# A change to a kernel

A Trainium2 kernel in raw Bass. Each change is traced through the code before it is run; then its result is given, and at the end why.

## The inputs

From the reference program:

~~~python
D_MODEL = 1024
BATCH = 1
SEQ = 512
DEPTH = 2
PLE_DIM = 256
HEAD_DIM = 64
ROPE_THETA = 10000.0
Q_BLOCK = 128
NEG = -1e30
BIG = 1e30
EPS = 1e-6
H_A = 8
W_A = H_A * HEAD_DIM
FORGET_BIAS_MEAN = 4.0
H_B = 8
G_B = 2
W_B = H_B * HEAD_DIM
KV_B = G_B * HEAD_DIM
L_CMP = 32
CMP_STRIDE = 16
CMP_HIDDEN = 256
L_SEL = 64
TOP_N = 16
SEL_Q_BLOCK = 64
WINDOW = 512
H_C = 4
DH_C = HEAD_DIM
W_C = H_C * 2 * DH_C
N_BRANCH = 3
SPLIT_SIZES = (W_A, W_A, W_A, H_A, W_A,
               W_B, KV_B, KV_B, KV_B, KV_B, KV_B, KV_B, 3 * H_B, W_B,
               2 * H_C * DH_C, 2 * H_C * DH_C, W_C, W_C,
               N_BRANCH * D_MODEL)
N_IN = sum(SPLIT_SIZES)
kernel_name = 'hybrid_fox_nsa_diff_gated_merge'
_drawn_inputs = setup_inputs
def setup_inputs(seed: int = 0) -> dict:
    key = jax.random.key(seed)
    ks = jax.random.split(key, 24)
    f32 = jnp.float32
    def nrm(k, shape, scale):
        return jax.random.normal(k, shape, f32) * scale
    x = nrm(ks[0], (BATCH, SEQ, D_MODEL), 1.0)
    p = nrm(ks[1], (DEPTH, BATCH, SEQ, PLE_DIM), 1.0)
    offset = jax.random.randint(ks[2], (BATCH, 1), 0, 1024, dtype=jnp.int32)
    positions = offset + jnp.arange(SEQ, dtype=jnp.int32)[None, :]
    return {
        'x': x,
        'p': p,
        'positions': positions,
        'norm_g': 1.0 + nrm(ks[3], (DEPTH, D_MODEL), 0.02),
        'w_in': nrm(ks[4], (DEPTH, D_MODEL, N_IN), D_MODEL ** -0.5),
        'b_forget': FORGET_BIAS_MEAN + nrm(ks[5], (DEPTH, H_A), 0.5),
        'cmp_pe_k': nrm(ks[6], (DEPTH, L_CMP, HEAD_DIM), 0.1),
        'cmp_w1_k': nrm(ks[7], (DEPTH, L_CMP * HEAD_DIM, CMP_HIDDEN), (L_CMP * HEAD_DIM) ** -0.5),
        'cmp_b1_k': nrm(ks[8], (DEPTH, CMP_HIDDEN), 0.01),
        'cmp_w2_k': nrm(ks[9], (DEPTH, CMP_HIDDEN, HEAD_DIM), CMP_HIDDEN ** -0.5),
        'cmp_pe_v': nrm(ks[10], (DEPTH, L_CMP, HEAD_DIM), 0.1),
        'cmp_w1_v': nrm(ks[11], (DEPTH, L_CMP * HEAD_DIM, CMP_HIDDEN), (L_CMP * HEAD_DIM) ** -0.5),
        'cmp_b1_v': nrm(ks[12], (DEPTH, CMP_HIDDEN), 0.01),
        'cmp_w2_v': nrm(ks[13], (DEPTH, CMP_HIDDEN, HEAD_DIM), CMP_HIDDEN ** -0.5),
        'diff_lam': nrm(ks[14], (DEPTH, 4, DH_C), 0.1),
        'diff_subln_g': 1.0 + nrm(ks[15], (DEPTH, 2 * DH_C), 0.02),
        'w_br_a': nrm(ks[16], (DEPTH, W_A, D_MODEL), W_A ** -0.5),
        'w_br_b': nrm(ks[17], (DEPTH, W_B, D_MODEL), W_B ** -0.5),
        'w_br_c': nrm(ks[18], (DEPTH, W_C, D_MODEL), W_C ** -0.5),
        'w_out': nrm(ks[19], (DEPTH, D_MODEL, D_MODEL), D_MODEL ** -0.5),
        'w_ple': nrm(ks[20], (DEPTH, PLE_DIM, D_MODEL), PLE_DIM ** -0.5),
        'w_ple_gate': nrm(ks[21], (DEPTH, D_MODEL, D_MODEL), D_MODEL ** -0.5),
        'final_g': 1.0 + nrm(ks[22], (D_MODEL,), 0.02),
    }
def setup_inputs(seed=0):
    import zlib
    import numpy as np
    out = dict(_drawn_inputs(seed))
    spreads = {}
    factors = {'norm_g': 4.647,
     'b_forget': 2.827,
     'cmp_pe_k': 8.0,
     'cmp_w1_k': 3.285,
     'cmp_b1_k': 8.0,
     'cmp_w2_k': 3.374,
     'cmp_pe_v': 4.86,
     'cmp_b1_v': 23.221,
     'diff_subln_g': 8.0,
     'final_g': 7.97}
    for name, (base, spread) in spreads.items():
        noise = np.random.default_rng([zlib.crc32(name.encode()), seed]).standard_normal(out[name].shape)
        drawn = base * np.exp(spread * noise) if base else spread * noise
        out[name] = __import__('jax').numpy.asarray(drawn.astype(out[name].dtype))
    for name, factor in factors.items():
        out[name] = (out[name] * factor).astype(out[name].dtype)
    return out
~~~

## The kernel

This version passes the check below. Parts that the changes do not touch are left out, as marked.

~~~python
from contextlib import ExitStack
import numpy as np
import concourse.bass as bass
from concourse import mybir
ALU = mybir.AluOpType
ACT = mybir.ActivationFunctionType
AX = mybir.AxisListType
F32 = mybir.dt.float32
F32R = mybir.dt.float32r
BF16 = mybir.dt.bfloat16
I32 = mybir.dt.int32
P = 128
HD = 64
# ... lines 14 to 23 left out
RAW = 4
SPL = 2
NP_ = 4
# ... lines 27 to 32 left out
    return "ABC"[u // 4]
def dense_tiles():
    st = {-1: [("va", 0), ("va", 1), ("va", 2), ("va", 3), ("fg", 0), ("qa", 0), ("ka", 0), ("qa", 1)]}
# ... lines 36 to 42 stand in the diff
    st[7] = [("qc", 0), ("zb", 3), ("kc", 0), ("mga", 6), ("bra", 6), ("mga", 7), ("bra", 7)]
    st[8] = [("qc", 1), ("mgb", 0), ("kc", 1), ("zc", 0), ("brb", 0), ("mgb", 1), ("brb", 1)]
    st[9] = [("qc", 2), ("mgb", 2), ("kc", 2), ("zc", 1), ("brb", 2), ("mgb", 3), ("brb", 3)]
    st[10] = [("qc", 3), ("mgb", 4), ("kc", 3), ("zc", 2), ("brb", 4), ("mgb", 5), ("brb", 5)]
    st[11] = [("mgb", 6), ("brb", 6), ("mgb", 7), ("brb", 7), ("zc", 3), ("mgc", 0), ("mgc", 1)]
    return st
KT = {"bra": 4, "brb": 4, "brc": 4, "ple": 2}
ROTATED = ("qb", "ksb", "kwb", "qc", "kc")
# ... lines 51 to 56 left out
    return 4 if kind in ("w1k", "w1v") else kt(kind)
def evac_first(tiles, t):
    return tiles[t][0] in ROTATED + VALUES and t + 1 < len(tiles) and kt(tiles[t + 1][0]) == 8 \
        and tiles[t + 1][0] not in ("w1k", "w1v")
class Count:
    def __init__(self):
        self.order = {}
    def add(self, key):
        assert key not in self.order, key
        self.order[key] = len(self.order) + 1
    def after(self, key):
        return self.order[key]
    def __len__(self):
        return len(self.order)
def make_schedule(NQ):
    stages = dense_tiles()
    tiles = []
# ... lines 74 to 92 left out
    follow = []
# ... lines 94 to 102 left out
    def emit_group(g):
        t, k = g
        items.append(("mm", t, k))
        kind = tiles[t][0]
        step_follow()
        if k == steps(kind) - 1:
            items.append(("end", t))
# ... lines 110 to 115 stand in the diff
                follow.extend([[3, ("lf1", t)], [7, ("gates", t)], [9, ("lf2", t)]])
            if kind == "brb" and tiles[t][1] == 7:
                for u in range(8, 11):
                    follow.append([1 + u - 8, ("YS", u)])
            if kind in ("kcb", "vcb"):
                follow.extend([[1, ("half", t)], [2, ("flat", t)], [5, ("flatlo", t)]])
            if kind == "w1k" and tiles[t][1] == 3:
                follow.extend([[12, ("ht", t)], [16, ("kcmp", t)]])
            if kind == "w1v" and tiles[t][1] == 3:
# ... lines 125 to 131 left out
    for s in range(UNITS):
        groups = list(dense_groups(s))
        rs = [r for r, x in enumerate(rows) if x[0] == s]
# ... lines 135 to 137 left out
        for t, _ in groups:
# ... lines 139 to 209 left out
def hybrid_trunk(nc, x, p, positions, norm_g, w_in, b_forget, cmp_pe_k, cmp_w1_k, cmp_b1_k, cmp_w2_k,
                 cmp_pe_v, cmp_w1_v, cmp_b1_v, cmp_w2_v, diff_lam, diff_subln_g,
                 w_br_a, w_br_b, w_br_c, w_out, w_ple, w_ple_gate, final_g, rope_consts, layer_consts, out):
    _, S, D = x.shape
# ... lines 214 to 220 left out
    tiles, rows, prob_rows, items = make_schedule(NQ)
# ... lines 222 to 224 left out
    T3 = T2 + 2 * NM
    assert NM % 4 == 0
# ... lines 227 to 233 stand in the diff
            kind, n, _ = tiles[it[1]]
            if kind in ACT_EVAC:
                act_evac.add(it[1])
            if kind in DVE_EVAC:
                dve_evac.add(it[1])
            if kind in ROTATED:
# ... lines 240 to 247 stand in the diff
            (pt_act if it[1] % 2 and branch(prob_rows[it[1]][0]) == "B" else pt_dve).add(it[1])
        elif it[0] == "YS":
            ysplit.add(it[1])
    DA0 = NM
    rows_before = {}
    for r, x_ in enumerate(rows):
        rows_before.setdefault(x_[0], r)
    th_slot, n_th = {}, 0
    for t, (kind, n, _) in enumerate(tiles):
        if kind in ("fg", "za", "zb", "zc", "mga", "mgb", "mgc"):
# ... lines 258 to 263 left out
    for k, x_ in enumerate(prob_rows):
# ... lines 265 to 273 left out
    def sources(L, kind, n):
# ... lines 275 to 278 left out
        if kind in ("qb", "zb"):
            return [(slice(0, P), slice(HD * g, HD * g + HD), w_cols(L, w_in, COL[kind] + 256 * g + HD * n, HD, 8))
                    for g in range(2)]
        if kind in ("w1k", "w1v"):
            w = cmp_w1_k if kind == "w1k" else cmp_w1_v
            src = w[bass.ds(L, 1), n * 512:(n + 1) * 512, :]
            return [(slice(0, P), slice(0, HIDDEN), src.rearrange("a (k p) n -> p (a k) n", p=P))]
        if kind in ("mga", "mgb", "mgc"):
# ... lines 287 to 291 left out
        if kind in ("bra", "brc"):
# ... lines 293 to 301 left out
    for t, (kind, n, _) in enumerate(tiles):
# ... lines 303 to 305 left out
    with ctx:
        def sb(name, shape, dt=F32):
            return ctx.enter_context(nc.sbuf_tensor(name, shape, dt))
# ... lines 309 to 311 left out
        def sem(name):
            s = ctx.enter_context(nc.semaphore(name))
            sems.append(s)
            return s
        xT = sb("xT", [P, NM, S])
        acc = sb("acc", [P, NM, S])
        h_hi = sb("h_hi", [P, NM, S], F32R)
        h_lo = sb("h_lo", [P, NM, S], F32R)
# ... lines 320 to 333 stand in the diff
        x1_lo = part(NM, NM).rearrange("p (m s) -> p m s", m=NM)
        y_hi = sb("y_hi", [P, 4, S], F32R)
        y_lo = sb("y_lo", [P, 4, S], F32R)
        y_f = sb("y_f", [P, 4, S])
        v_ac = sb("v_ac", [P, NQ, 512])
        v_b = sb("v_b", [P, NQ, 256])
        probs = sb("probs", [P, NP_, S])
        pT = sb("pT", [P, 2, S])
        zs = sb("zs", [P, S])
        th = sb("th", [P, 2, S])
# ... lines 344 to 352 stand in the diff
        ssum = zs
        ident = sb("ident", [P, P])
        ones = sb("ones", [P, 1])
        maskb = sb("maskb", [P, S], BF16)
        cmask = sb("cmask", [P, NQ, C32])
        self_ = sb("self_", [P, 8])
        selr = sb("selr", [P, 8], F32R)
        ck = sb("ck", [P, S], F32R)
        par = sb("par", [P, PAR])
        nrm = sb("nrm", [P, 5, NQ])
        w2k = y_f[:, 1, 128:384].rearrange("p (a c) -> p a c", a=2)
        w2v = y_f[:, 1, 384:512].rearrange("p (a c) -> p a c", a=2)
        bfor = sb("bfor", [8, 1])
        lconst = sb("lconst", [P, 2])
        rconst = sb("rconst", [P, 2])
        lams = sb("lams", [P, 8])
        gsc = sb("gsc", [P, 1])
# ... lines 370 to 375 stand in the diff
        pcT = sb("pcT", [P, 2, P])
        cmx = sb("cmx", [P, 2 * NQ])
        nmax = sb("nmax", [P, 8])
        sums = sb("sums", [P, 2, NQ, 6])
# ... lines 380 to 386 stand in the diff
        msq = sb("msq", [P, 4, NQ])
        halfs = sb("halfs", [P, NQ])
        sqj = cs_[:].rearrange("p i h c -> p (i h c)")[:, 0:P]
        lamr = tmp[:, 0:4 * HD]
        hacc = tmp[0:2 * C32, 0:HIDDEN]
        b1 = {"w1k": qf[0:2 * C32, 0:HIDDEN], "w1v": pcT[0:2 * C32].rearrange("p g q -> p (g q)")}
# ... lines 393 to 396 left out
        Sc = [bank("S0"), bank("S1")]
# ... lines 398 to 401 left out
        def f(ap):
            return ap.bitcast(F32)
        i_ld, i_const, i_pe, i_dve, i_act = (sem(n) for n in ("i_ld", "i_const", "i_pe", "i_dve", "i_act"))
# ... lines 405 to 411 left out
        tile_of = {x_[:2]: t for t, x_ in enumerate(tiles)}
        names = ("par2_ld h_hi_s h_lo_s act_hi dve_lo pe_dense act_evac dve_evac dve_chain sw_ld pool_rot dve_rm "
# ... lines 414 to 421 stand in the diff
        o_xg, o_tr, o_ev, o_nrm, o_sum, o_ms, o_pow, o_new, o_sd, o_sa = (sem(n) for n in (
            "o_xg", "o_tr", "o_ev", "o_nrm", "o_sum", "o_ms", "o_pow", "o_new", "o_sd", "o_sa"))
# ... lines 424 to 430 left out
        def pt_wait(M, eng, k):
# ... lines 432 to 453 left out
            return ("gate", "ple")[(t - T2) % 2]
        def landed_at(t):
# ... lines 456 to 468 stand in the diff
                rows_ = [(norm_g.rearrange("a (m p) -> (a m) p", p=P), 0, PAR_PK),
                         (cmp_pe_k.rearrange("a (m two) d -> (a m) (two d)", two=2), PAR_PK, 16 * DEPTH),
# ... lines 471 to 473 left out
                def x_part(j):
                    cols = slice(j * D // XQ, (j + 1) * D // XQ)
                    sp.dma_start(x_tok[:, :, cols], x.rearrange("a (t p) d -> p (a t) d", p=P)[:, :, cols]).then_inc(i_x[j], 16)
                x_part(0)
                for src, r, n in rows_:
                    sp.dma_start(prow[r:r + n, :], src).then_inc(i_par, 16)
                for L in range(DEPTH):
                    M, raw_ld = MM[L], raw_lds[L]
                    def load(L, kind, n, t):
                        for ps, cs, src in sources(L, kind, n):
                            width = HIDDEN if kind in ("w1k", "w1v") else P
                            dst = raw[ps, ring(L, t, RAW), 0:kt(kind) * P].rearrange("p (k n) -> p k n", n=width)[:, :, cs]
# ... lines 486 to 522 left out
                    for dst, src in small:
                        sp.dma_start(dst, src).then_inc(M["par2_ld"], 16)
                    for t in range(RAW, 6):
                        static_load(t)
                    for it in items:
                        if it[0] == "end" and tiles[it[1]][0] in ROTATED:
                            n = rots.after(it[1])
# ... lines 530 to 540 stand in the diff
                        static_load(t)
                for i in range(NQ):
                    sp.wait_ge(o_sa if i % 2 else o_sd, i // 2 + 1)
                    sp.dma_start(out.rearrange("a (t p) d -> p (a t) d", p=P)[:, i, :], x_tok[:, i, :]).then_inc(o_st[i % 2], 16)
                for j in range(2):
                    sp.wait_ge(o_st[j], 32)
            @block.gpsimd
            def _(pool):
                pool.memset(ident[:], 0.0).then_inc(i_const, 1)
                pool.wait_ge(i_const, 1)
                pool.affine_select(out=ident[:], in_=ident[:], compare_op=ALU.not_equal, fill=1.0, base=0,
                                   pattern=[[-1, P]], channel_multiplier=1).then_inc(i_const, 1)
                pool.memset(ones[:], 1.0).then_inc(i_const, 1)
                pool.memset(maskb[:], 0.0).then_inc(i_const, 1)
                pool.memset(cmask[:], 0.0).then_inc(i_const, 1)
# ... lines 556 to 563 stand in the diff
                                   pattern=[[P, NQ], [-CS, C32]], channel_multiplier=1).then_inc(i_const, 1)
# ... lines 565 to 571 stand in the diff
                    pool.memset(flat, 0.0).then_inc(M["zero_s"], 1)
                    pool.wait_ge(M["nm_s"], L + 1)
                    pool.tensor_tensor(nrm[:, 2, :], nrm[:, 1, :], halfs[:], ALU.pow).then_inc(M["npow_s"], 1)
                    for it in items:
                        if it[0] == "swap":
                            n = rots.after(it[1])
# ... lines 578 to 589 stand in the diff
                    pool.wait_ge(M["dve_merge"], 1)
                    pool.memset(ssum[:], 0.0).then_inc(M["pool_sum"], 1)
                    for m in range(NM - last):
# ... lines 593 to 598 left out
            def _(pe):
                pe.wait_ge(i_const, 3)
# ... lines 601 to 614 left out
                for L in range(DEPTH):
# ... lines 616 to 619 left out
                    def dense(kind, t, k, step=None):
# ... lines 621 to 624 left out
                        last = k == kt(kind) - 1
# ... lines 626 to 632 left out
                    def hidden(n, t, k):
                        cs = slice(k * HIDDEN, (k + 1) * HIDDEN)
                        o = Dn[ring(L, t, 2)][:, 0:HIDDEN]
                        sl, m, last = ring(L, t, SPL), 4 * n + k, k == 3
# ... lines 637 to 660 left out
                    for it in items:
                        what = it[0]
                        if what == "mm":
                            t, k = it[1:]
                            kind, n, _ = tiles[t]
# ... lines 666 to 731 left out
                            pe.wait_ge(M["act_evac"], act_evac.after(tile_of[("qb", u - 4)]))
# ... lines 733 to 743 left out
                        elif what == "S":
                            r = it[1]
                            u, i, m, _ = rows[r]
                            b = u % 2
                            if i == 0:
                                if m == "a":
                                    pe.wait_ge(M["dve_evac"], dve_evac.after(tile_of[("ka", u)]))
# ... lines 751 to 777 stand in the diff
                            if m == "c":
                                pe.wait_ge(M["dve_comb"], NQ * (u - 8) + i + 1)
# ... lines 780 to 783 left out
                            src = probs[:, (r - 1 if m == "c" else r) % NP_, :]
# ... lines 785 to 787 left out
                        elif what == "V":
                            k = it[1]
                            u, i, m, h, r, last = prob_rows[k]
# ... lines 791 to 802 left out
                            else:
                                bi = 1 if m == "sel" else 2
                                c0 = (bi - 1) * P + HD * h
# ... lines 806 to 909 left out
            def _(act):
                A = act.activation
                act.wait_ge(i_const, 3)
                A(nrm[:, 3, 0:1], ones[:], ACT.Square).then_inc(i_act, 1)
                for L in range(DEPTH):
                    M, raw_ld, last_layer = MM[L], raw_lds[L], L == DEPTH - 1
                    def hi(t, i=None, k=8, parts=(0, 1)):
# ... lines 917 to 926 left out
                        for h in parts:
                            half = slice(h * n // 2, (h + 1) * n // 2)
# ... lines 929 to 953 left out
                    for it in items:
                        what = it[0]
                        if what == "mm" and it[1] == HEAD - 1:
                            k = it[2]
                            act.wait_ge(M["xn_s"], NM * L + k + 1)
                            if k < NM - 1:
                                act.wait_ge(M["va_step"], (NM - 1) * L + k + 1)
                            else:
                                act.wait_ge(M["pe_dense"], HEAD)
# ... lines 963 to 969 stand in the diff
                            kind, n, s = tiles[t]
                            D = Dn[ring(L, t, 2)]
# ... lines 972 to 974 left out
                            if kind in ACT_EVAC:
                                act.wait_ge(M["pe_dense"], t + 1)
                            if kind in ("fg", "za", "zb", "zc", "mga", "mgb", "mgc"):
                                c = len(th_free)
                                if c == 0:
                                    act.wait_ge(M["h2_lo_s"], NM * (L + 1))
# ... lines 981 to 987 left out
                                    th_free.append((M["dve_evac"], dve_evac.after(tile_of[("br" + kind[2], n)])))
                                else:
                                    th_free.append((M["dve_evac"], DE0 + n + 1))
                                A(th[:, c % 2, :], D[:], ACT.Tanh, scale=0.5).then_inc(M["act_evac"], 1)
                            if kind in ("qa", "ka"):
                                if n >= 2:
                                    act.wait_ge(M["pe_s"], rows_before[n - 1])
                                dst = (q_hi if kind == "qa" else k_hi)[n % 2]
                                A(dst, D[:], ACT.Copy, scale=QSCALE if kind == "qa" else 1.0).then_inc(M["act_evac"], 1)
# ... lines 997 to 1003 stand in the diff
                                dst = qf if kind == "qb" else rx
                                A(dst[:], D[:], ACT.Copy, scale=QSCALE if kind[0] == "q" else 1.0).then_inc(M["act_evac"], 1)
                            if kind in VALUES:
                                if last_vt is not None:
                                    act.wait_ge(M["pe_misc"], misc.after(("vt", last_vt)))
                                last_vt = t
                                A(vT, D[:], ACT.Copy).then_inc(M["act_evac"], 1)
                            if kind in ("w1k", "w1v") and n == 3:
                                act.wait_ge(M["dve_evac"], dve_evac.after(t))
                                A(hth, hacc, ACT.Tanh, scale=0.5).then_inc(M["act_hid"], 1)
                            if late_hi:
                                hi(t + 2)
                        elif what == "flat":
                            t = it[1]
                            act.wait_ge(M["dve_evac"], dve_evac.after(t))
                            if tiles[t][0] == "vcb":
                                act.wait_ge(M["pe_dense"], tile_of[("w1k", 3)] + 1)
                            A(flat_hi, flat, ACT.Copy).then_inc(M["act_flat"], 1)
                        elif what == "lf1":
                            act.wait_ge(M["lf_s"], L + 1)
                            A(lf[:, 2, :], lf[:, 1, :], ACT.Exp, scale=-1.0).then_inc(M["act_lf"], 1)
                            act.wait_ge(M["lam_s"], L + 1)
                            A(lams[:, 2:4], lams[:, 0:2], ACT.Exp).then_inc(M["act_lam"], 1)
                            act.wait_ge(M["act_lf"], 1)
                            A(lf[:, 3, :], lf[:, 2, :], ACT.Ln, bias=1.0).then_inc(M["act_lf"], 1)
# ... lines 1029 to 1039 stand in the diff
                                n = (i + 1) * P
                                c = {"a": 0, "c": 0, "sel": 2, "win": 4}[m] + h
                                act.wait_ge(M["dve_max"], r + 1)
                                A(probs[:, r % NP_, 0:n], probs[:, r % NP_, 0:n], ACT.Exp, scale=-1.0,
                                  bias=nmax[:, r % 8:r % 8 + 1], accum_out=sums[:, u % 2, i, c:c + 1]).then_inc(M["act_exp"], 1)
                        elif what == "T" and it[1] in pt_act.order:
                            copy_pt(M, act, it[1])
                        elif what == "cs":
                            act.wait_ge(M["cs_s"], it[1] - 3)
                            if it[1] > 4:
                                act.wait_ge(M["pe_misc"], misc.after(("ct", it[1] - 1)))
# ... lines 1051 to 1062 left out
                                act.wait_ge(M["pe_dense"], tile_of[(("bra", "brb")[u // 4 - 1], NM - 1)] + 1)
# ... lines 1064 to 1106 left out
                    def next_hi(t, parts):
# ... lines 1108 to 1110 left out
                        for h in parts:
                            half = slice(h * n // 2, (h + 1) * n // 2)
                            A(w_hi[:, ring(L + 1, t, SPL), half], raw[:, ring(L + 1, t, RAW), half], ACT.Copy).then_inc(MM[L + 1]["act_hi"], 1)
                    for m in range(NM):
# ... lines 1115 to 1122 left out
                        if not last_layer:
                            A(h_hi[:, m, :], xT[:, m, :], ACT.Copy, scale=gain(L + 1, m)).then_inc(MM[L + 1]["h_hi_s"], 1)
                        act.wait_ge(M["pool_sum"], max(m, 1))
                        A(probs[:, m % 2, :], xT[:, m, :], ACT.Square).then_inc(M["act_sq"], 1)
                        if last_layer:
                            if m >= 2:
                                act.wait_ge(o_tr, m - 1)
                            A(probs[:, 2 + m % 2, :], xT[:, m, :], ACT.Copy, scale=par[:, PAR_FIN + m:PAR_FIN + m + 1]).then_inc(o_xg, 1)
                act.wait_ge(o_new, 4)
                act.wait_ge(o_ev, NM)
                for i in range(1, NQ, 2):
# ... lines 1134 to 1140 stand in the diff
                    def link(ins):
                        nonlocal chained
                        chained += 1
                        ins.then_inc(M["dve_chain"], 1)
                        dve.wait_ge(M["dve_chain"], chained)
                    TT, STT, TS, RED = dve.tensor_tensor, dve.scalar_tensor_tensor, dve.tensor_scalar, dve.tensor_reduce
                    def lo(t, i=None, k=8):
                        sl, n = ring(L, t, SPL), (kt(kind_of(t)) if i is None else k) * P
                        for h, half in enumerate((slice(0, n // 2), slice(n // 2, n))):
                            dve.wait_ge(M["act_hi"], 2 * t + 1 + h if i is None else i * 8 + (2 * t + 1 + h))
                            TT(w_lo[:, sl, half], raw[:, ring(L, t, RAW), half], f(w_hi[:, sl, half]), ALU.subtract).then_inc(M["dve_lo"], 1)
# ... lines 1152 to 1191 left out
                    if L == 0:
# ... lines 1193 to 1196 left out
                        def angle_step(n):
# ... lines 1198 to 1205 left out
                            elif n == 2:
                                ins = TS(rs[:], rx[:], 1.0 / (2 * np.pi), MAGIC, ALU.mult, ALU.add)
                            elif n == 3:
                                ins = TS(rs[:], rs[:], MAGIC, None, ALU.subtract)
                            elif n < 7:
                                ins = STT(rx[:], rs[:], -(c1, c2, c3)[n - 4], rx[:], ALU.mult, ALU.add)
# ... lines 1212 to 1222 stand in the diff
                            ins.then_inc(i_ang, 1)
                    def blocks(t, g):
                        p0 = (PAR_PK if tiles[t][0] == "kcb" else PAR_PV) + 16 * L
                        tok = Dn[ring(L, t, 2)][HD * g:HD * g + HD, :].rearrange("p (c s) -> p s c", s=CS)
                        for par_ in range(2):
                            ps = slice(HD * par_, HD * par_ + HD)
# ... lines 1229 to 1234 left out
                    for it in items:
# ... lines 1236 to 1239 left out
                            dve.wait_ge(M["act_flat"], 1 if tiles[it[1]][0] == "kcb" else 2)
# ... lines 1241 to 1257 left out
                        elif what == "end":
# ... lines 1259 to 1269 left out
                            if kind == "fg":
                                dve.wait_ge(M["par2_ld"], 128)
                                TS(lf[:, 0, :], Db[0:8, :], bfor[:, 0:1], None, ALU.add).then_inc(done, 1)
                                dve.wait_ge(done, dve_evac.after(t))
                                link(TS(lf[:, 1, :], lf[:, 0, :], -1.0, None, ALU.mult))
                                TT(lf[:, 1, :], lf[:, 1, :], lf[:, 0, :], ALU.max).then_inc(M["lf_s"], 1)
                                lv = lamr.rearrange("p (a two d) -> p a two d", a=2, two=2)
                                link(TT(tmp[:, 2 * P:3 * P].rearrange("p (a d) -> p a d", a=2), lv[:, :, 0, :], lv[:, :, 1, :], ALU.mult))
                                RED(lams[:, 0:2], tmp[:, 2 * P:3 * P].rearrange("p (a d) -> p a d", a=2), AX.X, ALU.add).then_inc(M["lam_s"], 1)
                            elif kind in ("qa", "ka"):
                                src, dst = (q_hi, q_lo) if kind == "qa" else (k_hi, k_lo)
                                STT(dst[n % 2], Db[:], QSCALE if kind == "qa" else 1.0, f(src[n % 2]),
                                    ALU.mult, ALU.subtract).then_inc(done, 1)
# ... lines 1283 to 1294 stand in the diff
                                else:
                                    dve.wait_ge(M["zero_s"], L + 1)
                                blocks(t, 0)
                            elif kind in ("w1k", "w1v"):
                                if n == 0 and kind == "w1v":
                                    dve.wait_ge(M["pe_misc"], misc.after(("ht", tile_of[("w1k", 3)])))
                                if n:
                                    dve.wait_ge(done, dve_evac.after(tile_of[(kind, n - 1)]))
# ... lines 1303 to 1307 left out
                            elif kind in ("bra", "brb"):
                                first = kind == "bra"
                                dst = acc[:, n, :] if first else rt[:]
                                dve.wait_ge(M["act_evac"], act_evac.after(tile_of[("mg" + kind[2], n)]))
# ... lines 1312 to 1337 left out
                        elif what == "vt":
                            t = it[1]
                            kind, n, s = tiles[t]
                            dst = v_b[:, :, P * (kind == "vwb"):P * (kind == "vwb") + P] if kind[0:2] in ("vs", "vw") else v_ac[:, :, n * P:(n + 1) * P]
# ... lines 1342 to 1349 left out
                        elif what == "ht":
                            dve.wait_ge(M["pe_misc"], misc.after(it))
# ... lines 1352 to 1354 left out
                        elif what == "kcmp":
                            dve.wait_ge(M["pe_misc"], misc.after(it))
                            for g in range(2):
                                ps = slice(HD * g, HD * g + HD)
                                ins = TS(kcmpT[ps, C32 * g:C32 * g + C32], Mb[ps, C32 * g:C32 * g + C32], 0.5, None, ALU.mult)
# ... lines 1360 to 1379 stand in the diff
                                dve.wait_ge(M["pe_s"], r + 1)
                                if r >= 8:
# ... lines 1382 to 1384 left out
                                dve.tensor_tensor_reduce(probs[:, r % NP_, 0:n], Sc[r % 2][:, 0:n], maskb[:, S - n:S],
                                                         -1.0, 3.0e38, ALU.add, ALU.min,
                                                         nmax[:, r % 8:r % 8 + 1]).then_inc(M["dve_max"], 1)
                        elif what == "T" and it[1] in pt_dve.order:
                            copy_pt(M, dve, it[1])
                        elif what == "CB":
                            r = it[1]
                            u, i, _, _ = rows[r]
# ... lines 1393 to 1574 left out
def kernel(**inputs):
# ... lines 1576 to 1581 left out
    half = HD // 2
# ... lines 1583 to 1587 left out
    for name in _INS + ["rope_consts", "layer_consts"]:
# ... lines 1589 to 1591 left out
        args.append(nc.dram_tensor(f"in_{name}_dram", a.shape, _mybir.dt.from_np(a.dtype), kind="ExternalInput").ap())
    args.append(nc.dram_tensor("out_dram", inputs["x"].shape, F32, kind="ExternalOutput").ap())
# ... lines 1594 to 1596 left out
~~~

## The check

Each version is built for the chip and then run in the instruction-level simulator with its race detector on. The run must end, and the outputs must be finite and agree with the reference within bounds. A version can fail by a data race, a semaphore race, a deadlock, NaN or inf, wrong values, a read of memory that it has not written, or a refusal by the build. The simulator fills memory that was never written with NaN and refuses most reads of bytes that still belong to an earlier tile.

## Change 1, to the kernel above

~~~diff
--- before.py
+++ after.py
@@ -36,7 +36,7 @@
     st[0] = [("kcb", 0), ("ka", 1), ("za", 0), ("w1k", 0)]
     st[1] = [("qa", 2), ("ka", 2), ("w1k", 1), ("ksb", 0), ("w1k", 2), ("za", 1)]
     st[2] = [("qa", 3), ("w1k", 3), ("ka", 3), ("za", 2), ("vcb", 0)]
-    st[3] = [("qb", 0), ("w1v", 0), ("kwb", 0), ("w1v", 1), ("za", 3), ("w1v", 2), ("vsb", 0), ("w1v", 3), ("vwb", 0)]
+    st[3] = [("qb", 0), ("w1v", 0), ("vsb", 0), ("w1v", 1), ("kwb", 0), ("w1v", 2), ("za", 3), ("w1v", 3), ("vwb", 0)]
     st[4] = [("qb", 1), ("vc", 0), ("zb", 0), ("mga", 0), ("bra", 0), ("mga", 1), ("bra", 1)]
     st[5] = [("qb", 2), ("vc", 1), ("zb", 1), ("mga", 2), ("bra", 2), ("mga", 3), ("bra", 3)]
     st[6] = [("qb", 3), ("vc", 2), ("zb", 2), ("vc", 3), ("mga", 4), ("bra", 4), ("mga", 5), ("bra", 5)]
@@ -110,6 +110,7 @@
             if kind in ROTATED:
                 follow.append([8, ("swap", t)])
                 follow.append([11, ("rot", t)])
+                follow.append([17 if kind == "kwb" else 12, ("put", t)])
             if kind in VALUES:
                 follow.append([5, ("vt", t)])
             if kind == "fg":
@@ -227,7 +228,7 @@
     assert all(kind == "va" for kind, _, _ in tiles[:HEAD])
     PAR_PK, PAR_PV, PAR_SUB, PAR_FIN = NM * DEPTH, (NM + 16) * DEPTH, (NM + 32) * DEPTH, (NM + 33) * DEPTH
     PAR = PAR_FIN + NM
-    act_evac, dve_evac, rots, qk_ready, misc = Count(), Count(), Count(), Count(), Count()
+    act_evac, dve_evac, rots, placed, misc = Count(), Count(), Count(), Count(), Count()
     pt_act, pt_dve, ysplit, hids = Count(), Count(), Count(), Count()
     for it in items:
         if it[0] == "end":
@@ -240,8 +241,8 @@
                 rots.add(it[1])
             if kind in ("w1k", "w1v") and n == 3:
                 hids.add(kind)
-        elif it[0] == "rot":
-            qk_ready.add(tiles[it[1]][:2])
+        elif it[0] == "put":
+            placed.add(tiles[it[1]][:2])
         elif it[0] in ("vt", "gates", "ht", "kcmp", "vcmp", "cs", "ct", "Y"):
             misc.add(it)
         elif it[0] == "T":
@@ -320,14 +321,15 @@
         raw = sb("raw", [P, RAW, 8 * P])
         w_hi = sb("w_hi", [P, SPL, 8 * P], F32R)
         w_lo = sb("w_lo", [P, SPL, 8 * P], F32R)
-        at_arena = -(-nc.sbuf_base // 32) * 32
         arena = sb("arena", [P, 16 * S], F32R)
-        vbd = nc.alloc_sbuf_tensor_at("vbd", [P, 2, P], F32, offset=at_arena + 12 * S * 4)
         def part(n, k=1):
             return arena[:, n * S:(n + k) * S]
-        q_hi, q_lo = [part(0), part(1)], [part(2), part(3)]
-        k_hi, k_lo = [part(4), part(5)], [part(6), part(7)]
-        ks_hi, ks_lo, kw_hi, kw_lo = part(8), part(9), part(10), part(11)
+        def half(h):
+            return slice(HD * h, HD * h + HD)
+        q_hi, q_lo = [part(0), part(2)], [part(1), part(3)]
+        k_hi, k_lo = [part(4), part(6)], [part(5), part(7)]
+        q_st = [[part(2 * b + h) for h in range(2)] for b in range(2)]
+        KC, KS, KW = (4, 8), 8, 12
         flat_both = part(12, 4).rearrange("p (m c) -> p m c", m=16)
         flat_hi, flat_lo = flat_both[:, :, 0:2 * C32], flat_both[:, :, 2 * C32:4 * C32]
         x1_hi = part(0, NM).rearrange("p (m s) -> p m s", m=NM)
@@ -344,9 +346,8 @@
         vT = y_f[:, 3, :]
         qf = sb("qf", [P, S])
         rx = sb("rx", [P, S])
-        rs = sb("rs", [P, S])
-        rb = sb("rb", [P, S])
-        rc = sb("rc", [P, S])
+        rcs = sb("rcs", [P, 2 * S])
+        rc, rs = rcs[:, 0:S], rcs[:, S:2 * S]
         flat = v_b[:].rearrange("p i c -> p (i c)").rearrange("p (m c) -> p m c", m=16)
         cosT = sb("cosT", [P, S])
         sinT = sb("sinT", [P, S])
@@ -370,6 +371,7 @@
         gates = sb("gates", [P, NQ, 24])
         lf = probs[0:8]
         hid = y_f[:, 2, :].rearrange("p (a g b c) -> p a g b c", a=2, g=2, b=4)
+        vbd = sb("vbd", [P, 2, P])
         kcmpT = sb("kcmpT", [P, 2 * C32])
         cs_ = sb("cs_", [P, NQ, 2, C32])
         pc = cs_
@@ -380,7 +382,8 @@
         coef = sb("coef", [P, 2, 8])
         y_q = sb("y_q", [P, NQ, P])
         prow = y_q[0:PAR, 0, :]
-        diag = rb
+        diag = rs
+        new_hi, new_lo = rs[:].bitcast(F32R), rc[:].bitcast(F32R)
         xn = [probs[:, j, :] for j in range(NP_)] + [th[:, 0, :], th[:, 1, :], y_f[:, 0, :], y_f[:, 2, :]]
         rcol = nrm[:, 4, :]
         tmp = sb("tmp", [P, 384])
@@ -414,8 +417,8 @@
                  "dve_rs act_rot qk_s pe_s dve_max act_exp dve_comb pe_t pt_act_s pt_dve_s pe_v dve_norm_o yq_s yqc_s "
                  "pe_misc dve_misc dve_ysplit act_ys dve_hid act_hid act_lf ck_s cs_s act_cx cprob_s ms_s pool_pow "
                  "act_msq act_merge dve_merge act_x1 x1_s dve_acc dve_x act_sq pool_sum pe_p dve_p act_p flat_s "
-                 "act_flat").split()
-        once = "nm_s npow_s diag_s pe_norm pe_rb lam_s act_lam lf_s p_ld zero_s xn_s vz_s va_step h2_hi_s h2_lo_s".split()
+                 "act_flat put_s").split()
+        once = "nm_s npow_s diag_s pe_norm pe_rb lam_s act_lam lf_s p_ld zero_s xn_s va_step h2_hi_s h2_lo_s".split()
         ONCE = {n: sem(n) for n in once}
         MM = [{**ONCE, **{n: sem(f"{n}_{L}") for n in names}} for L in range(DEPTH)]
         raw_lds = [[sem(f"raw_ld{j}_{L}") for j in range(RAW)] for L in range(DEPTH)]
@@ -456,13 +459,26 @@
             if t < T0:
                 return landed[t]
             return slot_sum[t % RAW] + 16 * ((t - T0) // RAW + 1)
-        def rot_dst(kind, n):
-            if kind == "ksb":
-                return ks_hi, ks_lo, None
+        def places(kind, n):
+            if kind[0] == "q":
+                return [(q_st[n % 2][h][half((h + part_) % 2), :], rcs[half(h), part_ * S:(part_ + 1) * S])
+                        for h in range(2) for part_ in range(2)]
+            at = {"ksb": KS, "kwb": KW, "kc": KC[n % 2]}[kind]
+            return [(part(at + 2 * h, 2)[half(g), :], rcs[half(h), :]) for h in range(2) for g in range(2)]
+        def place(M, eng, t):
+            kind, n, _ = tiles[t]
+            eng.wait_ge(M["qk_s"], rots.after(t))
             if kind == "kwb":
-                return kw_hi, kw_lo, None
-            u = (4 if kind == "qb" else 8) + n
-            return (k_hi[u % 2], k_lo[u % 2], u) if kind == "kc" else (q_hi[u % 2], q_lo[u % 2], u)
+                eng.wait_ge(M["pe_dense"], tile_of[("w1v", 3)] + 1)
+            elif kind != "ksb":
+                eng.wait_ge(M["pe_s"], rows_before[(4 if kind == "qb" else 8) + n - 1])
+            for dst, src in places(kind, n):
+                eng.dma_start(f(dst), src).then_inc(M["put_s"], 16)
+        put_sum, at_ = {}, 0
+        for x_ in placed.order:
+            at_ += 16 * len(places(*x_))
+            put_sum[x_] = at_
+        put_before = {x_: put_sum[x_] - 16 * len(places(*x_)) for x_ in put_sum}
         with nc.Block() as block:
             @block.sync
             def _(sp):
@@ -530,11 +546,13 @@
                             src = qf if tiles[it[1]][0] == "qb" else rx
                             sp.wait_ge(M["act_evac"], act_evac.after(it[1]))
                             if n > 1:
-                                sp.wait_ge(M["pool_rot"], n - 1)
+                                sp.wait_ge(M["put_s"], put_before[tiles[it[1]][:2]])
                             for a, b in ((0, 32), (32, 0), (64, 96), (96, 64)):
                                 sp.dma_start(rs[a:a + 32, :], src[b:b + 32, :]).then_inc(M["sw_ld"], 16)
                         if it[0] == "end" and it[1] + 6 < T0 + 4:
                             static_load(it[1] + 6)
+                        if it[0] == "put":
+                            place(M, sp, it[1])
                     sp.wait_ge(M["dve_ysplit"], 12)
                     sp.dma_start(p_tok, p[bass.ds(L, 1)].rearrange("a b (t p) c -> p (a b t) c", p=P)).then_inc(M["p_ld"], 16)
                     for t in range(T0 + RAW, T3):
@@ -556,8 +574,9 @@
                 pool.memset(self_[:], 0.0).then_inc(i_const, 1)
                 pool.memset(halfs[:], -0.5).then_inc(i_const, 1)
                 pool.memset(kcmpT[:], 0.0).then_inc(i_const, 1)
+                pool.memset(vbd[:], 0.0).then_inc(i_const, 1)
                 pool.memset(f(ck[:]), 0.0).then_inc(i_const, 1)
-                pool.wait_ge(i_const, 9)
+                pool.wait_ge(i_const, 10)
                 pool.affine_select(out=maskb[:, S - P:S], in_=maskb[:, S - P:S], compare_op=ALU.is_ge, fill=NEG, base=0,
                                    pattern=[[-1, P]], channel_multiplier=1).then_inc(i_const, 1)
                 pool.affine_select(out=cmask[:], in_=cmask[:], compare_op=ALU.is_ge, fill=NEG, base=-31,
@@ -565,7 +584,7 @@
                 for n, r in enumerate((0, 32, HD, HD + 32)):
                     pool.affine_select(out=self_[:], in_=self_[:], compare_op=ALU.not_equal, fill=1.0, base=-r,
                                        pattern=[[-1, 8]], channel_multiplier=1).then_inc(i_const, 1)
-                    pool.wait_ge(i_const, 12 + n)
+                    pool.wait_ge(i_const, 13 + n)
                 pool.tensor_copy(selr[:], self_[:]).then_inc(i_const, 1)
                 for L in range(DEPTH):
                     M, last = MM[L], L == DEPTH - 1
@@ -578,12 +597,7 @@
                             if L == 0 and n == 1:
                                 pool.wait_ge(i_ang, ANGLE_STEPS + 1)
                             pool.wait_ge(M["sw_ld"], 64 * n)
-                            if n > 1:
-                                pool.wait_ge(M["dve_rs"], n - 1)
-                            pool.tensor_tensor(rb[:], rs[:], sinT[:], ALU.mult).then_inc(M["pool_rot"], 1)
-                        if it[0] == "ht" and tiles[it[1]][0] == "w1v":
-                            pool.wait_ge(M["pe_dense"], it[1] + 1)
-                            pool.memset(vbd[:], 0.0).then_inc(M["vz_s"], 1)
+                            pool.tensor_tensor(rs[:], rs[:], sinT[:], ALU.mult).then_inc(M["pool_rot"], 1)
                         if it[0] == "YN":
                             pool.wait_ge(M["ms_s"], it[1] - 7)
                             pool.tensor_tensor(msq[:, 2, :], msq[:, 1, :], halfs[:], ALU.pow).then_inc(M["pool_pow"], 1)
@@ -751,27 +765,30 @@
                                     if u == 0:
                                         pe.wait_ge(M["ck_s"], 3)
                                 elif m == "c":
-                                    pe.wait_ge(M["qk_s"], qk_ready.after(("kc", u - 8)))
-                                elif m == "sel":
-                                    pe.wait_ge(M["qk_s"], qk_ready.after(("qb", u - 4)))
-                            if r >= 2:
-                                pe.wait_ge(M["dve_max"], r)
-                            ka, kb = {"a": (k_hi[b], k_lo[b]), "c": (k_hi[b], k_lo[b]),
-                                      "sel": (ks_hi, ks_lo), "win": (kw_hi, kw_lo)}[m]
+                                    pe.wait_ge(M["put_s"], max(put_sum[("qc", u - 8)], put_sum[("kc", u - 8)]))
+                                elif u > 4:
+                                    pe.wait_ge(M["put_s"], put_sum[("qb", u - 4)])
+                                else:
+                                    pe.wait_ge(M["put_s"], max(put_sum[("qb", 0)], put_sum[("ksb" if m == "sel" else "kwb", 0)]))
                             n = (i + 1) * P
                             qs = slice(i * P, n)
-                            for step, (qx, kx) in enumerate(((q_hi[b], ka), (q_lo[b], ka), (q_hi[b], kb))):
-                                last = step == 2 and m != "a"
+                            if m == "a":
+                                if r >= 2:
+                                    pe.wait_ge(M["dve_max"], r)
+                                for step, (qx, kx) in enumerate(((q_hi, k_hi), (q_lo, k_hi), (q_hi, k_lo))):
+                                    for h in range(2):
+                                        pe.matmul(Sc[h][:, 0:n], qx[b][half(h), qs], kx[b][half(h), 0:n], start=(step == 0), stop=False)
                                 for h in range(2):
-                                    ps = slice(HD * h, HD * h + HD)
-                                    ins = pe.matmul(Sc[h][:, 0:n], qx[ps, qs], kx[ps, 0:n], start=(step == 0), stop=last)
-                                    if last:
-                                        ins.then_inc(M["pe_s"], 1)
-                            if m == "a":
-                                for h in range(2):
-                                    ps, hh = slice(HD * h, HD * h + HD), 2 * u + h
+                                    ps, hh = half(h), 2 * u + h
                                     pe.matmul(Sc[h][:, 0:n], selr[ps, hh:hh + 1].to_broadcast([HD, P]), ck[ps, 0:n],
                                               start=False, stop=True).then_inc(M["pe_s"], 1)
+                            else:
+                                at = {"c": KC[u % 2], "sel": KS, "win": KW}[m]
+                                for h in range(2):
+                                    pe.wait_ge(M["dve_max"], r - 1 + h)
+                                    qx = q_st[b][h][:, qs]
+                                    pe.matmul(Sc[h][:, 0:n], qx, part(at + 2 * h)[:, 0:n], start=True, stop=False)
+                                    pe.matmul(Sc[h][:, 0:n], qx, part(at + 2 * h + 1)[:, 0:n], start=False, stop=True).then_inc(M["pe_s"], 1)
                         elif what == "T":
                             k = it[1]
                             u, i, m, h, r, _ = prob_rows[k]
@@ -963,7 +980,7 @@
                             A(h_hi[:, k, :], xn[k], ACT.Copy).then_inc(M["h2_hi_s"], 1)
                         elif what == "mm" and it[1:] == (HEAD + 2, 0) and L == 0:
                             act.wait_ge(i_ang, ANGLE_STEPS)
-                            A(cosT[:], rb[:], ACT.Sin).then_inc(i_act, 1)
+                            A(cosT[:], rs[:], ACT.Sin).then_inc(i_act, 1)
                             A(rc[:], rx[:], ACT.Sin).then_inc(i_act, 1)
                         elif what == "end":
                             t = it[1]
@@ -997,7 +1014,6 @@
                             if kind in ROTATED:
                                 r = rots.after(t)
                                 if r > 1:
-                                    act.wait_ge(M["sw_ld"], 64 * (r - 1))
                                     act.wait_ge(M["dve_rm"], r - 1)
                                 if kind == "qb" and n:
                                     act.wait_ge(M["pe_misc"], misc.after(("cs", 3 + n)))
@@ -1029,11 +1045,8 @@
                         elif what == "rot":
                             t = it[1]
                             kind, n, s = tiles[t]
-                            hi_, lo_, u = rot_dst(kind, n)
                             act.wait_ge(M["dve_rs"], rots.after(t))
-                            if u is not None and u >= 2:
-                                act.wait_ge(M["pe_s"], rows_before[u - 1])
-                            A(hi_, rc[:], ACT.Copy).then_inc(M["act_rot"], 1)
+                            A(new_hi, rc[:], ACT.Copy).then_inc(M["act_rot"], 1)
                         elif what == "S":
                             for r in (it[1], it[1] + 1):
                                 u, i, m, h = rows[r]
@@ -1134,7 +1147,7 @@
                     A(x_tok[:, i, :], x_tok[:, i, :], ACT.Copy, scale=rcol[:, i:i + 1]).then_inc(o_sa, 1)
             @block.vector
             def _(dve):
-                dve.wait_ge(i_const, 16)
+                dve.wait_ge(i_const, 17)
                 for L in range(DEPTH):
                     M, last_layer = MM[L], L == DEPTH - 1
                     chained = 0
@@ -1212,11 +1225,11 @@
                             elif n == 7:
                                 ins = TS(rx[:], rx[:], -3.1415925, 3.1415925, ALU.max, ALU.min)
                             elif n == 8:
-                                ins = TS(rb[:], rx[:], -1.0, None, ALU.mult)
+                                ins = TS(rs[:], rx[:], -1.0, None, ALU.mult)
                             elif n == 9:
-                                ins = TT(rb[:], rb[:], rx[:], ALU.max)
+                                ins = TT(rs[:], rs[:], rx[:], ALU.max)
                             elif n == 10:
-                                ins = TS(rb[:], rb[:], -1.0, float(np.pi / 2), ALU.mult, ALU.add)
+                                ins = TS(rs[:], rs[:], -1.0, float(np.pi / 2), ALU.mult, ALU.add)
                             else:
                                 dve.wait_ge(i_act, 3)
                                 ins = TS(sinT[:], rc[:], rconst[:, 1:2], None, ALU.mult)
@@ -1283,12 +1296,6 @@
                             elif kind in ("za", "zb", "zc"):
                                 slot = th_slot[t]
                                 STT(zs[:], th[:, slot, :], 1.0, Db[:], ALU.add, ALU.mult).then_inc(done, 1)
-                            elif kind in ROTATED:
-                                r = rots.after(t)
-                                dve.wait_ge(M["act_evac"], act_evac.after(t))
-                                if r > 1:
-                                    dve.wait_ge(M["qk_s"], r - 1)
-                                TT(rc[:], (qf if kind == "qb" else rx)[:], cosT[:], ALU.mult).then_inc(M["dve_rm"], 1)
                             elif kind in ("kcb", "vcb"):
                                 if kind == "vcb":
                                     dve.wait_ge(M["flat_s"], 1)
@@ -1360,20 +1367,19 @@
                             ins.then_inc(M["dve_misc"], 1)
                         elif what == "vcmp":
                             dve.wait_ge(M["pe_misc"], misc.after(it))
-                            dve.wait_ge(M["vz_s"], L + 1)
                             for q in range(4):
                                 ps, cs = slice(32 * q, 32 * q + 32), slice(HD * (q % 2), HD * (q % 2) + HD)
                                 ins = TS(vbd[ps, q // 2, cs], Mb[ps, cs], 0.5, None, ALU.mult)
                             ins.then_inc(M["dve_misc"], 1)
                         elif what == "rot":
                             t = it[1]
-                            hi_, lo_, u = rot_dst(*tiles[t][:2])
                             r = rots.after(t)
                             dve.wait_ge(M["pool_rot"], r)
+                            TT(rc[:], (qf if tiles[t][0] == "qb" else rx)[:], cosT[:], ALU.mult).then_inc(M["dve_rm"], 1)
                             dve.wait_ge(M["dve_rm"], r)
-                            TT(rc[:], rc[:], rb[:], ALU.add).then_inc(M["dve_rs"], 1)
+                            TT(rc[:], rc[:], rs[:], ALU.add).then_inc(M["dve_rs"], 1)
                             dve.wait_ge(M["act_rot"], r)
-                            TT(lo_, rc[:], f(hi_), ALU.subtract).then_inc(M["qk_s"], 1)
+                            TT(new_lo, rc[:], rs[:], ALU.subtract).then_inc(M["qk_s"], 1)
                         elif what == "S":
                             for r in (it[1], it[1] + 1):
                                 n = (rows[r][1] + 1) * P
~~~

### Trace

1. Hunks in order.
- `st[3]`: reordered to qb0, w1v0, vsb, w1v1, kwb, w1v2, za3, w1v3, vwb.
- `follow`: new item `put`, delay 12 (17 for kwb).
- Counts: `qk_ready` becomes `placed`, keyed on `put`.
- SBUF: `vbd` leaves the arena; q/k hi and lo interleave; `q_st` parts 0-3, `KC=(4,8)`, `KS=8`, `KW=12`; `rb` goes; `rc`, `rs` are halves of `rcs` (F32); `diag = rs`; `new_hi`, `new_lo` are F32R views of `rs`, `rc`.
- Semaphores: `put_s` added, `vz_s` removed.
- `places`, `place`, `put_sum`, `put_before`: SBUF-to-SBUF DMAs from `rcs` into the arena.
- SP: the swap DMAs wait on `put_s` instead of `pool_rot`; `place` is called.
- Pool: `memset(vbd)`, `i_const` 10 and 13+n; in-place `rs*sinT`; the `dve_rs` wait and per-layer `vbd` memset go.
- PE `S`: waits on `put_s`; two K=128 matmuls per head for c, sel, win.
- ACT: `Sin` reads `rs`; the `sw_ld` wait and the `pe_s` wait in `rot` go; writes `new_hi`.
- DVE: `i_const` 17; angle steps use `rs`; the cos product moves from `end` to `rot`; writes `new_lo`.

2. `i_const`. Memset ident 1, select 2, ones 3, maskb 4, cmask 5, self_ 6, halfs 7, kcmpT 8, vbd 9, ck 10: the wait of 10 fits. Two selects give 12, the four `self_` selects 13 to 16, the `selr` copy 17. DVE waits 17, so `vbd` is zeroed before `vcmp`. `vcmp` writes the same four blocks in each layer, and the zero blocks survive.

3. Layout and values. After `rot`, `rs` holds hi and `rc` holds lo. For q, part_ 0 is `rcs[:, 0:S]` = lo into `q_st[b][h][half(h)]`, and part_ 1 is hi into the other half. For k, `part(at+2h, 2)[half(g)]` gets `rcs[half(h), :]`, so `part(at+2h)` holds lo in both halves and `part(at+2h+1)` holds hi in both. The two matmuls sum to (lo+hi)·lo + (lo+hi)·hi, the whole product. Shapes are [64,512] for q and [64,1024] for k on both sides. Four DMAs per put, 64 per put, so `put_sum` = 64r and `put_before` = 64(r−1). `f(dst)` makes both sides F32, so no cast is asked of SP. Space: `rb` (2048 B) goes and `vbd` (1024 B) comes.

4. Chain of rotation r, order ksb(1), qb0(2), kwb(3), qb1..3, qc0, kc0, up to kc3(14). ACT evac, then SP swap into `rs` (`sw_ld` 64r), Pool product (`pool_rot` r), DVE cos into `rc` (`dve_rm`), add (`dve_rs`), ACT `new_hi` (`act_rot`), DVE `new_lo` (`qk_s`), SP put. Is `rs` overwritten by swap r while put r−1 reads it? `sp.wait_ge(M["put_s"], put_before[...])` closes it, and for r=2 it needs 64. DVE's write of `rc` follows `pool_rot` r, hence swap r, hence put r−1. The removed ACT wait `sw_ld` is covered: `dve_rm` r−1 now comes after `pool_rot` r−1, which follows `sw_ld` 64(r−1). `new_hi` overwrites `rs` after `dve_rs`, when DVE's add has read it.

5. Can `put_s` be met by mixed increments? The Trainium skill, "DMA: Bandwidth & Descriptors", warns that two DMAs in flight on one semaphore can fill each other's count. Put r is issued on SP after swap r, which waited for 64(r−1), so only one group of four is in flight and every wait is a multiple of 64. The semaphore is per layer. No mixing.

6. Deadlock through item order? Each engine walks `items`; a cycle needs a wait on a later item. SP at `end` r needs put r−1 earlier in the list. ACT at `end` r needs `dve_rm` r−1, now raised at `rot` r−1 (delay 11). Counting groups with `steps` of 8 for projection tiles and 4 for w1v:
- qb0 to kwb end: 4+8+4+8 = 24, above 12.
- kwb to w1v3 end: 4+8+4 = 16. The put at 17 falls after it, which `pe_dense` tile+1 needs.
- kwb to qb1 end: 16+8+8 = 32, above 17.
- qc0 to kc0: zb3 8 + kc0 8 = 16. kc0 to qc1: 8+4+8+4+8 = 32. Stages 8 to 10 give 16 and at least 24.
The reorder of `st[3]` serves this. The put's `pe_s` wait on `rows_before[u−1]` needs unit u−2 finished, and tile qb1 sits in stage 4, after unit 3. PE's wait on `put_sum[("kc",0)]` at unit 8: kc0 leaves 24 groups in stage 7. For kwb at unit 4 the put falls in vwb, still stage 3. How rows interleave with groups is left out.

7. Arena overwrites by put.
- q put (parts 2b, 2b+1) waits until unit u−2 has finished its scores.
- kc0 goes to parts 4-7 after unit 6; A units ended long before.
- kc1 goes to parts 8-11 = KS after `rows_before[8]`, when all B rows are done.
- kc2 and kc3 wait on units 8 and 9.
- kwb goes to parts 12-15 over `flat_hi/lo`, after `pe_dense` of w1v3; `flatlo` precedes those matmuls.
- ksb has no extra wait, as the direct ACT write had none. Parts 8-11 were last `x1_lo` of the previous layer, read by PE before the ksb tile's own `pe_dense`, which the chain of step 4 inherits.
- Next layer's `flat_hi` write follows the kcb matmul of that layer, after all win rows on PE.

8. PE score waits. `dve_max` ≥ r−1+h: bank `Sc[h]` was last read by row r−2+h, whose count is r−1+h. For r=40: 39 and 40. `pe_s` still rises twice per item. The `cs` matmul on `qf` is unaffected.

9. `rs` as `diag` and angle scratch. Step 8 overwrites `rs` after steps 4-6 read it, assuming the `i_ang` waits in the left-out head of `angle_step`. Swap 1 has no wait of its own (n = 1), but ACT's `Sin` reading `rs` precedes the ksb evac on ACT by several tiles with waits in between. Layer 1's `diag` write must follow put 14 of layer 0: PE waited on `put_sum[("kc",3)]` at unit 11, before the layer ends. In layer 0 `diag` now shares bytes with angle steps 2-6 as well as 8-10, where earlier it shared with steps 8-10 only. The lines that write and read `diag`, and the place where `angle_step` is called, are left out.

10. Legality. `new_lo` writes in place over `rc`, fully overlapping, with both inputs at partition 0. The matmul operands are F32R, K=128, N ≤ 512. On F32R matmul operands filled by an F32 DMA the Trainium skill does not say.

11. No printed line gives a fault. The riskiest new access is the swap and cos write into `rcs` against the previous put, closed by `sp.wait_ge(M["put_s"], put_before[...])`. The unseen `diag` ordering and the schedule interleave remain open risks. The version is expected to pass.

Verdict before the run: it passes the check (chance of passing: 66 in 100).

### Result

The version passed the check. It also gave the right result on a Trainium2 chip.

## Why change 1 passed

A near version read memory that it had not written, or went out of bounds:

~~~text
RuntimeError: Attempt to read data for sbuf tensor trio_49 (id: 27) accessed memory that's potentially conflicting with
  - rc (line 310, 
~~~

From that version to this one (the hunks that bear on the fault; 4 others are left out):

~~~diff
--- before.py
+++ after.py
@@ -347,10 +346,7 @@
         vT = y_f[:, 3, :]
         qf = sb("qf", [P, S])
-        at_ck = -(-nc.sbuf_base // 32) * 32
-        ck = sb("ck", [P, S], F32R)
-        rc = sb("rc", [P, S])
         rx = sb("rx", [P, S])
-        trio = nc.alloc_sbuf_tensor_at("trio", [P, 3 * S], F32, offset=at_ck)
-        rs = sb("rs", [P, S])
+        rcs = sb("rcs", [P, 2 * S])
+        rc, rs = rcs[:, 0:S], rcs[:, S:2 * S]
         flat = v_b[:].rearrange("p i c -> p (i c)").rearrange("p (m c) -> p m c", m=16)
         cosT = sb("cosT", [P, S])
@@ -387,4 +384,5 @@
         prow = y_q[0:PAR, 0, :]
         diag = rs
+        new_hi, new_lo = rs[:].bitcast(F32R), rc[:].bitcast(F32R)
         xn = [probs[:, j, :] for j in range(NP_)] + [th[:, 0, :], th[:, 1, :], y_f[:, 0, :], y_f[:, 2, :]]
         rcol = nrm[:, 4, :]
@@ -462,14 +460,10 @@
                 return landed[t]
             return slot_sum[t % RAW] + 16 * ((t - T0) // RAW + 1)
-        def early(kind, n):
-            return kind in ("ksb", "kwb") or (kind, n) == ("qb", 0)
-        def rot_hi(kind, n):
-            return rx[:].bitcast(F32R) if early(kind, n) else ck[:]
         def places(kind, n):
-            c0 = S if early(kind, n) else 0
             if kind[0] == "q":
-                return [(q_st[n % 2][h][half(g), :], trio[half(h), c0 + g * S:c0 + (g + 1) * S]) for h in range(2) for g in range(2)]
+                return [(q_st[n % 2][h][half((h + part_) % 2), :], rcs[half(h), part_ * S:(part_ + 1) * S])
+                        for h in range(2) for part_ in range(2)]
             at = {"ksb": KS, "kwb": KW, "kc": KC[n % 2]}[kind]
-            return [(part(at + 2 * h, 2)[half(g), :], trio[half(h), c0:c0 + 2 * S]) for h in range(2) for g in range(2)]
+            return [(part(at + 2 * h, 2)[half(g), :], rcs[half(h), :]) for h in range(2) for g in range(2)]
         def place(M, eng, t):
             kind, n, _ = tiles[t]
@@ -1055,7 +1047,5 @@
                             kind, n, s = tiles[t]
                             act.wait_ge(M["dve_rs"], rots.after(t))
-                            if (kind, n) == ("qb", 1):
-                                act.wait_ge(M["pe_s"], rows_before[4])
-                            A(rot_hi(kind, n), rc[:], ACT.Copy).then_inc(M["act_rot"], 1)
+                            A(new_hi, rc[:], ACT.Copy).then_inc(M["act_rot"], 1)
                         elif what == "S":
                             for r in (it[1], it[1] + 1):
@@ -1385,14 +1375,10 @@
                             t = it[1]
                             r = rots.after(t)
-                            kind, n, _ = tiles[t]
-                            dve.wait_ge(M["act_evac"], act_evac.after(t))
-                            if r > 1:
-                                dve.wait_ge(M["put_s"], put_before[(kind, n)])
-                            TT(rc[:], (qf if kind == "qb" else rx)[:], cosT[:], ALU.mult).then_inc(M["dve_rm"], 1)
                             dve.wait_ge(M["pool_rot"], r)
+                            TT(rc[:], (qf if tiles[t][0] == "qb" else rx)[:], cosT[:], ALU.mult).then_inc(M["dve_rm"], 1)
                             dve.wait_ge(M["dve_rm"], r)
                             TT(rc[:], rc[:], rs[:], ALU.add).then_inc(M["dve_rs"], 1)
                             dve.wait_ge(M["act_rot"], r)
-                            TT(rc[:].bitcast(F32R), rc[:], f(rot_hi(kind, n)), ALU.subtract).then_inc(M["qk_s"], 1)
+                            TT(new_lo, rc[:], rs[:], ALU.subtract).then_inc(M["qk_s"], 1)
                         elif what == "S":
                             for r in (it[1], it[1] + 1):
~~~

The tightest place is the source of the put DMAs. A k put moves hi and lo as one [64, 1024] read, so the two must lie side by side. `rcs = sb("rcs", [P, 2 * S])` with `rc, rs = rcs[:, 0:S], rcs[:, S:2 * S]` makes them views of one tensor, and `new_hi, new_lo` are bitcasts of those views. Every byte that `places` reads as `rcs[half(h), :]` was therefore written under the name `rcs`. Reuse by the next swap is held by `sp.wait_ge(M["put_s"], put_before[...])`.

The near version got adjacency by an alias: `trio = nc.alloc_sbuf_tensor_at("trio", [P, 3 * S], F32, offset=at_ck)` laid over `ck`, `rc` and `rx`. DVE wrote `rc` under its own name, and `places` read `trio[half(h), c0:c0 + 2 * S]`. The message names that pair: a read of `trio_49` conflicting with `rc`. The failing read is likely the first put, ksb with `c0 = S`. The rule comes from the message: a DMA's read through one tensor of bytes last written through another is refused.

The earlier passing kernel also aliased `vbd` over the arena, but wrote it as `vbd` (`pool.memset(vbd[:], 0.0)`) before use. No chip run of the near version is shown.

The trace in hindsight. Steps 3 and 4 decided it: hi and lo traced into the halves of `rcs`, and the reuse closed by `put_before` = 64(r−1). The trace did not state that one tensor name covers both write and read, which the near version lacked. One statement is false as worded: step 9 says that swap 1 has no wait of its own, but it waits on `sp.wait_ge(M["act_evac"], act_evac.after(it[1]))`. Only the `put_s` wait is skipped for n = 1, and the `act_evac` wait is what places the swap after the `Sin` that reads `rs`. Step 6's group counts add up, but they assumed a `kt` of 8 for projection tiles; the body of `kt` and the row interleave are left out. Step 9 rested on unseen `diag` lines and `i_ang` waits, and step 7 on the unseen reads of `x1_lo`. The simulator pass settles the interleave, the `diag` ordering and the waits as checked there. The right result on the chip settles step 10's doubt about F32R operands filled by an F32 DMA for that run.

To carry over. When a change needs one DMA to read two neighbouring SBUF buffers as a single range, check that both are slices of the tensor named in the read. A DMA's read through an `alloc_sbuf_tensor_at` alias is refused by the simulator if the bytes it reads were last written under another tensor's name.
